# A change to a kernel

A Trainium2 kernel in raw Bass. Each change is traced through the code before it is run; then its result is given, and at the end why.

## The inputs

From the reference program:

~~~python
D_MODEL = 1024
BATCH = 1
SEQ = 512
DEPTH = 1
GRID_W = 64
CTX_LEN = 256
H_RET = 4
RET_DK = 128
RET_DV = 128
RET_W = H_RET * RET_DV
H_GDN = 4
GDN_DK = 128
GDN_DV = 128
GDN_W = H_GDN * GDN_DV
SHORT_CONV = 3
CHUNK = 128
ROPE_BASE = 10000.0
N_STATE = 2 * RET_W + 2 * GDN_W + 4 * H_GDN
N_QUERY = 2 * RET_W + 2 * GDN_W + 2 * D_MODEL
N_IN = N_STATE + N_QUERY
N_EXPERTS = 64
TOP_K = 8
N_GROUPS = 8
TOPK_GROUPS = 4
D_EXPERT = 256
D_SHARED = 256
ROUTED_SCALE = 2.5
EXPERT_BLOCK = 128
EPS = 1e-6
D_MIX = D_MODEL
CONV_CH = D_MIX // 2
CONV_WIDTH = 31
N_HEADS = 8
HEAD_DIM = (D_MIX - CONV_CH) // N_HEADS
ATTN_W = N_HEADS * HEAD_DIM
NA_ROWS = 8
NA_COLS = 16
QB_W = 16
KB_W = 32
N_EXPERTS_2 = 16
D_EXPERT_2 = 2048
EC_FACTOR = 2
N_MOD = 6
NEG_INF = -1e30
W_IN_COLS = 2 * CONV_CH + 3 * ATTN_W
_drawn_inputs = setup_inputs
def setup_inputs(seed=0):
    out = dict(first_inputs(seed))
    for name, value in second_inputs(seed + 1).items():
        if name != "x":
            out[name + "_2"] = value
    return out
def setup_inputs(seed=0):
    import zlib
    import numpy as np
    out = dict(_drawn_inputs(seed))
    spreads = {}
    factors = {'norm_mix_post': 3.65,
     'norm_ffn_post': 5.486,
     'ret_gn_w': 4.362,
     'gdn_norm_w': 4.1,
     'ctx_2': 3.268,
     'b_mod_2': 4.5,
     'norm_mix_g_2': 8.0,
     'conv_b_2': 8.0,
     'conv_ln_g_2': 8.0,
     'conv_ln_b_2': 8.0,
     'rpb_2': 8.0,
     'norm_ffn_g_2': 8.0}
    for name, (base, spread) in spreads.items():
        noise = np.random.default_rng([zlib.crc32(name.encode()), seed]).standard_normal(out[name].shape)
        drawn = base * np.exp(spread * noise) if base else spread * noise
        out[name] = jnp.asarray(drawn.astype(out[name].dtype))
    for name, factor in factors.items():
        out[name] = (out[name] * factor).astype(out[name].dtype)
    return out
~~~

## The kernel

This version passes the check below. Parts that the changes do not touch are left out, as marked.

~~~python
from contextlib import ExitStack
import concourse.bass as bass
import numpy as np
from concourse import mybir
ALU = mybir.AluOpType
ACT = mybir.ActivationFunctionType
F32 = mybir.dt.float32
I32 = mybir.dt.int32
U32 = mybir.dt.uint32
AX = mybir.AxisListType.X
EPS = 1e-6
NX, NC = 4, 2
# ... lines 13 to 54 left out
    cols, at = {}, 0
# ... lines 56 to 63 left out
        self.sem, self.unit, self.n, self.table, self.total = sem, unit, 0, {}, None
    def up(self, *step):
        self.n += self.unit
        assert self.total is None or self.n <= self.table[step], (step, self.n)
        if self.total is None:
            self.table[step] = self.n
        return self.sem, self.unit
    def at(self, *step):
        return self.sem, self.table[step] if self.total is not None else 0
# ... lines 73 to 93 left out
        self.arena, self.at, self.hi = arena, lo, hi
# ... lines 95 to 107 left out
class Kernel:
    W = 53100
    def __init__(self, nc, ctx, I, out):
        self.nc, self.I, self.out = nc, I, out
        self.S = Signals(nc, ctx)
        self.arena = ctx.enter_context(nc.sbuf_tensor("arena", [128, self.W], F32))
        self.ps = [ctx.enter_context(nc.psum_tensor(f"b{i}", [128, 512], F32)) for i in range(8)]
        cst = Area(self.arena, 0, self.W)
        self.CT = cst(NCONST)
        self.C = {k: self.CT[:, a:a + n] for k, (a, n) in CCOLS.items()}
# ... lines 118 to 125 left out
        self.base1 = cst.at
# ... lines 127 to 129 left out
        self.eps = self.tiny(1)
# ... lines 131 to 135 left out
        self.h2d2 = self.h2d.rearrange("t (h d) -> (t h) d", h=2)
        self.ovd = dram("ovd", [65, 1], I32)
        self.slotd = dram("slotd", [128, 130], I32)
    def area(self, lo, hi=None):
        return Area(self.arena, lo, hi or self.W)
    def tiny(self, n):
        self.small_at += n
        assert self.small_at <= 1024
        return self.small[:, self.small_at - n:self.small_at]
class Norm:
    def __init__(self, K, name, tiles, bufs, trash, ssc, dstT, banks, shared=True):
        self.shared = shared
        self.K, self.name, self.tiles, self.bufs, self.trash = K, name, tiles, bufs, trash
        self.ssc, self.dstT, self.banks = ssc, dstT, banks
        S = K.S
        self.mm, self.dve, self.act, self.pool = S("norm_mm"), S("norm_dve"), S("norm_act"), S("norm_pool")
# ... lines 152 to 158 left out
        e.activation(r, r, ACT.Sqrt, bias=self.K.eps, scale=1.0 / 1024).then_inc(*self.act.up(n, "rms", i))
    def scale(self, e, i):
# ... lines 161 to 223 left out
class Rows:
    def __init__(self, K, name, rows, gains, banks):
        self.K, self.name, self.rows, self.gains, self.banks = K, name, rows, gains, banks
        S = K.S
        self.mm, self.dve, self.act = S("rows_mm"), S("rows_dve"), S("rows_act")
    def spread(self, e, n):
        N = len(self.banks)
        _, j, sel, _, _ = self.rows[n]
        for h in range(2):
            i = 2 * n + h
            if i >= N:
                b = (i - N) // 2
                e.wait_ge(*(self.act if self.rows[b][3] is None else self.dve).at(self.name, b, (i - N) % 2))
            g, b = (2 * j + h) % 4, (2 * j + h) // 4
            r = slice(32 * g, 32 * g + 2)
            e.matmul(self.K.ps[self.banks[i % N]][:, :], self.K.C[sel][r, :], self.K.msb[r, b, :],
                     start=True, stop=True).then_inc(*self.mm.up(self.name, n, h))
# ... lines 241 to 247 left out
    def take_dve(self, e, n):
        dst, _, _, gain, plus = self.rows[n]
        if gain is not None:
            for h in range(2):
                cs = slice(h * 512, (h + 1) * 512)
# ... lines 253 to 261 left out
def first_rows(K):
    S, C, I, ps, msb = K.S, K.C, K.I, K.ps, K.msb
# ... lines 264 to 266 left out
    gains = ar(1024).rearrange("p (n d) -> p n d", n=1)
    ring = [ar(6144) for _ in range(3)]
    ss = K.tiny(6)
    piece = lambda k: ring[k // 3][:, (k % 3) * 2048:(k % 3 + 1) * 2048]
    came_w = [S.dma(f"modw{k}") for k in range(8)]
    came_c, came_c2, came_b, came_const = S.dma("cvec"), S.dma("cvec2"), S.dma("modb"), S.dma("consts")
    came_gain, came_x, came_cx = S.dma("gains"), S.dma("x"), S.dma("cx")
    mm, dve, act_ = S("first_mm"), S("first_dve"), S("first_act")
    rows = Rows(K, "first", [(S1c, 0, "selc", None, 0.0), (A1c, 1, "selc", 0, 1.0),
                             (S1x, 0, "selx", None, 0.0), (A1x, 1, "selx", 0, 1.0)], gains, range(3, 8))
# ... lines 277 to 279 left out
    K.norm1, K.first_mm = norm, mm
# ... lines 281 to 338 left out
def projections(K):
    S, C, I, ps, HT = K.S, K.C, K.I, K.ps, K.HT
    ar = K.area(K.keep1)
    K.FM = FM = ar(12 * 772).rearrange("p (b n) -> p b n", b=12)
    K.RK = RK = ar(3072).rearrange("p (t n) -> p t n", t=6)
    K.RV = RV = ar(3072).rearrange("p (t n) -> p t n", t=6)
    K.RQ = RQ = ar(2048).rearrange("p (t n) -> p t n", t=4)
    GABf = ar(96)
    K.GAB = GABf.rearrange("p (t n) -> p t n", t=6)
    K.keep2 = ar.at
# ... lines 349 to 355 left out
    K.lg, K.alog, K.dtb = lgs[:, 0:8], lgs[:, 8:16], lgs[:, 16:24]
    came_w = [S.dma("win0"), S.dma("win1")]
    came_ab, came_cw, came_lg = S.dma("wab"), S.dma("convw"), S.dma("decays")
    mm, dve, act_, pool_ = S("proj_mm"), S("proj_dve"), S("proj_act"), S("proj_pool")
    K.proj_act, K.proj_dve, K.proj_pool, K.came_lg = act_, dve, pool_, came_lg
    SC = 128.0 ** -0.5
    groups = []
    for ci, (kind, b0) in enumerate((("g", 0), ("v", 4), ("q", 8)), 1):
# ... lines 364 to 370 left out
    for ci, (kind, M, tiles) in enumerate((("rk", RK, 6), ("rv", RV, 6)), 4):
# ... lines 372 to 387 left out
        for i, (kind, ci, dst, where, _) in enumerate(groups):
# ... lines 389 to 412 left out
        kind, where = groups[i][0], groups[i][3]
        return 96 if kind == "ab" else where[2] if kind in ("abT", "g", "v", "q") else 512
    def take_act(e, i):
        e.wait_ge(*mm.at(i))
        e.activation(groups[i][2], ps[i % 8][:, 0:width(i)], ACT.Copy,
                     scale=SC if groups[i][0] == "rk" else 1.0).then_inc(*act_.up("out", i))
# ... lines 419 to 461 left out
    K.wrq, K.came_wrq = wr[0], came_w[0]
    K.rope_k = Rope(K, "k", RK)
    K.rope_q = Rope(K, "q", RQ)
# ... lines 465 to 467 left out
        C, S = K.C, K.S
# ... lines 469 to 489 left out
        S, I = K.S, K.I
        self.K, self.mring = K, mring
# ... lines 492 to 494 left out
        self.pieces = [(j, hf, k) for j in range(5) for hf in range(2) for k in range(8)]
        self.came = [S.dma("modp0"), S.dma("modp1")]
        self.came_b, self.out = S.dma("modbias"), S.dma("modout")
        self.mm, self.dve = S("modrow_mm"), S("modrow_dve")
# ... lines 499 to 537 left out
def by_heads(K):
    S, FM, ps = K.S, K.FM, K.ps
    ar = K.area(K.keep2)
    ar(128), ar(36)
    K.KT = KT = ar(3072).rearrange("p (h n) -> p h n", h=4)
    K.QT = QT = ar(2048).rearrange("p (h n) -> p h n", h=4)
    K.KM = KM = ar(3072).rearrange("p (t n) -> p t n", t=6)
    K.VM = VM = ar(3072).rearrange("p (t n) -> p t n", t=6)
    K.keep3 = ar.at
# ... lines 547 to 549 left out
    SC = 128.0 ** -0.5
    mm, dve, act_, pool_ = S("heads_mm"), S("heads_dve"), S("heads_act"), S("heads_pool")
    K.heads_mm, K.heads_dve, K.heads_act, K.heads_pool = mm, dve, act_, pool_
# ... lines 553 to 564 left out
        for i, (kind, t) in enumerate(groups):
# ... lines 566 to 587 left out
        kind, t = groups[i]
        if kind == "rq":
            return K.RQ[:, t, :], ps[i % 7][:, :]
        if kind in dst:
# ... lines 592 to 650 left out
    S, C, ps = K.S, K.C, K.ps
# ... lines 652 to 662 left out
    K.keep4 = ar.at
    ra = K.area(K.R0, K.R0 + 4096)
    K.RO = RO = ra(2048).rearrange("p (t n) -> p t n", t=4)
    K.GO = ra(2048).rearrange("p (t n) -> p t n", t=4)
# ... lines 667 to 669 left out
    K.LA = LA = K.tiny(48).rearrange("p (t n) -> p t n", t=6)
    K.BE = BE = K.tiny(48).rearrange("p (t n) -> p t n", t=6)
# ... lines 672 to 674 left out
    mm, dve, act_, pool_ = S("ret_mm"), S("ret_dve"), S("ret_act"), S("ret_pool")
    K.ret = (mm, dve, act_, pool_)
    orders = ((4, 5, 0, 1, 2, 3), (5, 4, 3, 2, 1, 0))
# ... lines 678 to 680 left out
    bank = {g: ps[i % 7] for i, g in enumerate(groups)}
# ... lines 682 to 735 left out
        e.activation(CD, lg, ACT.Exp, scale=128.0).then_inc(*act_.up("cd"))
# ... lines 737 to 745 left out
        e.activation(w1, w1, ACT.Exp, scale=-1.0).then_inc(*act_.up("exp"))
# ... lines 747 to 755 left out
        e.tensor_tensor(DT, DT, per_col(C["up"], 4), ALU.mult).then_inc(*dve.up("dt", 0))
# ... lines 757 to 825 left out
def delta_rule(K):
    S, C, ps = K.S, K.C, K.ps
# ... lines 828 to 838 left out
    rows = ModRows(K, mring, gw(512))
    mm, dve, act_, pool_ = S("gdn_mm"), S("gdn_dve"), S("gdn_act"), S("gdn_pool")
    K.gdn = (mm, dve, act_, pool_)
    K.modrows = rows
# ... lines 843 to 877 left out
    bank = {x: ps[i % 7] for i, x in enumerate(order)}
    before = {x: order[i - 7] for i, x in enumerate(order) if i >= 7}
# ... lines 880 to 913 left out
        kind, lv = u
# ... lines 915 to 1012 left out
    def act_large(e, n, ph):
        s, d, t = units[n]
        B = sets[n % 3]
        if ph == 0:
# ... lines 1017 to 1023 left out
            e.activation(B["ET"], B["ET"], ACT.Exp).then_inc(*act_.up(n, "ET"))
            e.wait_ge(*dve.at(n, "rest"))
            e.activation(B["neg"][:, 0:4], B["neg"][:, 0:4], ACT.Exp).then_inc(*act_.up(n, "tail"))
        elif ph == 2:
# ... lines 1028 to 1034 left out
            e.activation(h64(B["off"][half(d), :]), p[half(d), :, half(1 - d)], ACT.Copy).then_inc(*act_.up(n, "T"))
# ... lines 1036 to 1125 left out
                    e.tensor_copy(S_[d], p[:, :]).then_inc(*dve.up(n, "S"))
# ... lines 1127 to 1130 left out
                    e.tensor_tensor(S_[d], S_[d], p[:, :], ALU.add).then_inc(*dve.up(n, "S"))
# ... lines 1132 to 1167 left out
    def sp(e):
        all_of(e, *K.ret)
        for tick in range(ticks):
            if tick < len(rows.pieces):
                rows.sp(e, tick)
    return pe, dve_, act, pool, sp
def mixer_out(K):
    S, C, I, ps, HT, X = K.S, K.C, K.I, K.ps, K.HT, K.X
    RO, GO = K.RO, K.GO
    ar = K.area(K.keep1)
# ... lines 1178 to 1181 left out
    GT = ar(8192).rearrange("p (t n) -> p t n", t=4)
# ... lines 1183 to 1185 left out
    A1c, S1c = GT[:, 2, 1024:2048], GT[:, 3, 1024:2048]
    GZf, RGf = GZ.rearrange("p t n -> p (t n)"), RG.rearrange("p t n -> p (t n)")
    RYf, GYf = RYT.rearrange("p h n -> p (h n)"), GYT.rearrange("p h n -> p (h n)")
    K.KFc = KFc = RYf[:, 0:1024].rearrange("p (b n) -> p b n", b=4)
    K.VTc = VTc = RYf[:, 1024:2048].rearrange("p (t n) -> p t n", t=2)
    K.A1x, K.S1x = GYf[:, 0:1024], GYf[:, 1024:2048]
    cbufs = [GT[:, i, 1024:2048] for i in range(2)]
    K.ss2 = ss2 = K.tiny(20)
    K.H2T = K.area(K.base1)(4096).rearrange("p (k n) -> p k n", k=8)
    r1, r2, r3 = K.tiny(16), K.tiny(16), K.tiny(16)
    K.ssm = ssm = K.tiny(12)
# ... lines 1197 to 1200 left out
    MT = K.area(K.keep1)(4096).rearrange("p (k n) -> p k n", k=8)
    HTc = K.area(K.base1 + 4096)(2048).rearrange("p (k n) -> p k n", k=8)
    came_gnw, came_x, came_gain, came_rows = S.dma("gnw"), S.dma("xagain"), S.dma("gainsout"), S.dma("rows2")
    came_w = [S.dma(f"wout{i}") for i in range(3)]
    mm, dve, act_, pool_ = S("out_mm"), S("out_dve"), S("out_act"), S("out_pool")
# ... lines 1206 to 1212 stand in the diff
                               (K.A1x, 1, "selx", 0, 1.0)], gw2.rearrange("p (n d) -> p n d", n=1), range(4, 8))
    norm_c = Norm(K, "mix2c", [(cx[:, i, :], A1c, S1c, i * 128) for i in range(2)], cbufs, RGf[:, 0:1024],
# ... lines 1215 to 1218 left out
    K.norm2, K.rows_first2 = norm, rows2
    came_cx, came_gain2, K.came_h2 = S.dma("cx2"), S.dma("gains2"), S.dma("h2rows")
# ... lines 1221 to 1224 left out
    groups += [("mt", t, h) for t in range(4) for h in range(2)]
    bank = {g: ps[i % 8] for i, g in enumerate(groups)}
# ... lines 1227 to 1235 left out
    def sp(e):
# ... lines 1237 to 1239 left out
        for n in range(10):
            if n == 9:
                e.wait_ge(*mm.at("go", 3, 1))
# ... lines 1243 to 1255 stand in the diff
        rows.done(e)
        all_of(e, K.modrows.out)
        e.dma_start(K.msb, K.modd).then_inc(*came_rows.up())
        for t in range(4):
            if t == 3:
                e.wait_ge(*mm.at("wo", 3, 0))
# ... lines 1262 to 1264 left out
    def pe(e):
        all_of(e, *K.gdn[1:])
        all_of(e, K.modrows.dve)
        for i, g in enumerate(groups):
# ... lines 1269 to 1296 left out
            else:
                _, t, half = g
                e.wait_ge(*dve.at("merged", t, 1))
                for q in range(4):
                    x = e.transpose(p[:, hs(q)], GT[:, t, hs(half * 4 + q)], K.ident)
# ... lines 1302 to 1311 stand in the diff
        wo(e, 1)
        e.wait_ge(*act_.at("wo", 0, 1))
# ... lines 1314 to 1316 left out
        wo(e, 2)
        e.wait_ge(*act_.at("wo", 1, 1))
# ... lines 1319 to 1321 left out
        wo(e, 3)
# ... lines 1323 to 1326 left out
        e.wait_ge(*act_.at("wo", 3, 1))
        e.wait_ge(*act_.at("k", 1))
        rows2.spread(e, 2)
        rows2.spread(e, 3)
        e.wait_ge(*rows2.dve.at("block2", 3, 1))
        norm.transpose(e, 2)
# ... lines 1333 to 1340 stand in the diff
                x = e.matmul(ps[2 * t + c][:, :], MT[:, k, hs(t)], w[:, k, :], start=(k == 0), stop=(k == 7))
            x.then_inc(*mm.up("wo", t, c))
    def context(e, kind, i):
# ... lines 1344 to 1346 left out
        if (kind, i) == ("k", 0):
            e.wait_ge(*act_.at("wo", 2, 1))
# ... lines 1349 to 1361 left out
    def act(e):
        all_of(e, *K.gdn)
        for n in range(6):
            for t in range(4):
                e.wait_ge(*mm.at("gate", n, t))
                dst = (RG, GZ)[n][:, t, :] if n < 2 else GT[:, t, (n - 2) * 512:(n - 1) * 512]
                e.activation(dst, bank["gate", n, t][:, :], ACT.Silu if n < 2 else ACT.Sigmoid).then_inc(*act_.up("gate", n, t))
            if n == 1:
                e.wait_ge(*dve.at("sums"))
                e.activation(r2, r2, ACT.Sqrt, bias=K.eps, scale=1.0 / 128).then_inc(*act_.up("sqrt", 2))
                e.activation(r3, r3, ACT.Sqrt, bias=K.eps, scale=1.0 / 128).then_inc(*act_.up("sqrt", 3))
        for kind, dst in (("ryt", RYT), ("gyt", GYT)):
# ... lines 1374 to 1376 left out
        for t in range(4):
            e.wait_ge(*mm.at("mt", t, 0))
            e.activation(MT[:, 0:4, hs(t)], heads(bank["mt", t, 0][:, :]), ACT.Copy).then_inc(*act_.up("mt", t, 0))
# ... lines 1380 to 1384 left out
        for t in range(4):
            O = GT[:, t, 0:1024]
            for c in range(2):
                e.wait_ge(*mm.at("wo", t, c))
                e.activation(O[:, c * 512:(c + 1) * 512], ps[2 * t + c][:, :], ACT.Copy).then_inc(*act_.up("wo", t, c))
# ... lines 1390 to 1393 left out
            e.activation(ssm[:, t:t + 1], ssm[:, t:t + 1], ACT.Sqrt, bias=K.eps, scale=1.0 / 1024).then_inc(*act_.up("rms", t))
# ... lines 1395 to 1422 left out
    def dve_(e):
# ... lines 1424 to 1434 left out
        e.tensor_reduce(r3, q2, AX, ALU.add).then_inc(*dve.up("sums"))
# ... lines 1436 to 1446 left out
        for kind, dst in (("ryt", RYT), ("gyt", GYT)):
# ... lines 1448 to 1451 left out
        for t in range(4):
            for c in range(2):
                for kind, at in (("ro", 0), ("go", 1024)):
                    cs = slice(at + c * 512, at + (c + 1) * 512)
                    e.wait_ge(*mm.at(kind, t, c))
                    e.tensor_tensor(GT[:, t, cs], GT[:, t, cs], bank[kind, t, c][:, :], ALU.mult).then_inc(*dve.up(kind, t, c))
                cs = slice(c * 512, (c + 1) * 512)
# ... lines 1459 to 1461 left out
        for t in range(4):
            e.wait_ge(*mm.at("mt", t, 1))
            e.tensor_copy(MT[:, 4:8, hs(t)], heads(bank["mt", t, 1][:, :])).then_inc(*dve.up("mt", t, 1))
        e.wait_ge(*came_gain.at("out"))
# ... lines 1466 to 1509 left out
def off(ap):
    return bass.IndirectOffsetOnAxis(ap=ap, axis=0)
RANKS2 = 32
BLOCKS = 64 + RANKS2
MID = 48
MORE = 56
def experts(K):
    S, C, I, ps = K.S, K.C, K.I, K.ps
# ... lines 1518 to 1526 left out
    K.after_ring = ar.at
# ... lines 1528 to 1794 left out
    def top8(e):
# ... lines 1796 to 1810 left out
        e.tensor_tensor(o5, gj, gi, ALU.is_equal).then_inc(*dve.up("equal"))
# ... lines 1812 to 1829 left out
        for t in range(4):
            e.max_index(IX.bitcast(U32)[:, t * 8:t * 8 + 8], V8[:, t * 8:t * 8 + 8], CA[:, t, :]).then_inc(*dve.up("topi", t))
        e.wait_ge(*dve.now())
        e.tensor_copy(IXf, IX.bitcast(U32)).then_inc(*dve.up("topf"))
        e.wait_ge(*dve.now())
        e.tensor_tensor(o3(OH), per_col(C["iota64"], 32), per_row(IXf, 32, 64), ALU.is_equal).then_inc(*dve.up("onehot"))
# ... lines 1836 to 1850 left out
    def place(e):
        e.wait_ge(*mm.at("counts"))
# ... lines 1853 to 1864 left out
        e.tensor_scalar(H[0:64, :], C["iota64"][0:64, :], rcol, None, ALU.is_equal).then_inc(*dve.up("H"))
# ... lines 1866 to 1910 left out
        e.tensor_tensor(PSW, per_col(C["iota64"], 32), per_row(Pf, 32, 64), ALU.is_equal).then_inc(*dve.up("PS"))
# ... lines 1912 to 1914 left out
        for n in range(32):
            if n >= 12:
                e.wait_ge(*mm.at("table", n - 12))
            e.tensor_scalar(BS[n % 12], C["iota"], Bf[:, n:n + 1], None, ALU.is_equal).then_inc(*dve.up("BS", n))
        e.wait_ge(*mm.at("table", 31))
        e.tensor_copy(TB, ps[6][:, 0:160]).then_inc(*dve.up("TB"))
        e.wait_ge(*mm.at("table2"))
        e.tensor_scalar(E0, ps[7][:, 0:160], 0.0, 8192.0, ALU.is_equal, ALU.mult).then_inc(*dve.up("E0"))
        e.wait_ge(*dve.now())
        e.scalar_tensor_tensor(out=GI.bitcast(I32), in0=ps[7][:, 0:160], scalar=C["below"], in1=E0, op0=ALU.add, op1=ALU.add).then_inc(*dve.up("slots"))
    def dve_(e):
# ... lines 1926 to 1932 left out
        for i in range(N):
            if i == MID:
                ov_dve(e)
            e.wait_ge(*act_.at("silu", i))
            e.tensor_tensor(HD[i % 2], HD[i % 2], ps[i % 2][:, 128:256], ALU.mult).then_inc(*dve.up("hid", i))
            if i + 1 < N:
                tokens_dve(e, i + 1)
    def tokens_dve(e, i):
        e.wait_ge(*mm.at("xt", i))
        if i >= 2:
            e.wait_ge(*mm.at("gu", i - 2))
# ... lines 1944 to 1946 left out
    def gather(e, i):
        if i < N:
# ... lines 1949 to 1951 left out
            e.indirect_dma_start(XG[i % 6], None, K.h2d2, off(GI.bitcast(U32)[:, b:b + 1]), bounds_check=1023,
                                 oob_is_err=False).then_inc(*came_xg[i % 6].up(i))
    def pool(e):
# ... lines 1955 to 1964 left out
        for i in range(6):
# ... lines 1966 to 1972 stand in the diff
            if i >= 3:
                e.wait_ge(*yout[(i - 3) % 4].at(i - 3))
# ... lines 1975 to 1980 stand in the diff
    gcol, wcol = K.tiny(1), K.tiny(1)
    XG += [later(512), later(512)]
    xr, yb, hd, hdt = later(512), later(512), later(128), later(128)
    xtr = later(512).rearrange("p (c n) -> p c n", c=4)
    b_gu, b_dn, b_t, b_ht = ps[MID % 2], ps[(MID + 1) % 2], ps[6 + (MID + 1) % 2], ps[2 + MID % 2]
    def more(e):
        all_of(e, came_ov)
        return e.value_load(K.ovd[0:1, 0:1], min_val=1, max_val=MORE)
    counts = {}
    def ov_sp(e, k):
        freed(e, k, "gu")
        freed(e, k, "dn")
        if isinstance(e, Count):
            return
        counts["sp"] = n = more(e)
        e.dma_start(K.ovd[64:65, :], K.ovd[0:1, :]).then_inc(o["free"], 16)
        with e.Fori(0, n) as i:
# ... lines 1998 to 2001 left out
    def ov_end(e):
        if isinstance(e, Count):
            return
        e.wait_ge(o["free"], counts["sp"] * 16 + 16)
        e.dma_start(K.ovd[64:65, :], K.ovd[0:1, :]).then_inc(o["end"], 16)
    def ov_slots(e, gi, ws):
        e.dma_start(gcol.bitcast(I32), K.slotd[:, gi], allow_slow_non_contiguous=True).then_inc(o["idx"], 16)
        e.dma_start(wcol.bitcast(I32), K.slotd[:, ws], allow_slow_non_contiguous=True).then_inc(o["idx"], 16)
    def ov_first(e):
        if isinstance(e, Count):
# ... lines 2012 to 2025 stand in the diff
            e.wait_ge(*yout[last % 4].at(last))
            e.indirect_dma_start(K.yd[0], off(gcol.bitcast(U32)), yb, None, bounds_check=1023, oob_is_err=False,
                                 compute_op=ALU.add).then_inc(o["yw"], 16)
# ... lines 2029 to 2034 stand in the diff
        with e.Fori(0, more(e)) as i:
            e.wait_ge(o["xg"], i * 16 + 16)
            for c in range(4):
                x = e.transpose(b_t[:, hs(c)], xr[:, hs(c)], K.ident)
# ... lines 2039 to 2045 left out
            x.then_inc(o["gu"], 1)
# ... lines 2047 to 2054 left out
    def ov_dve(e):
        if isinstance(e, Count):
            return
        with e.Fori(0, more(e)) as i:
# ... lines 2059 to 2066 left out
    def ov_act(e):
        if isinstance(e, Count):
            return
        with e.Fori(0, more(e)) as i:
            e.wait_ge(o["gu"], i + 1)
# ... lines 2072 to 2074 left out
def combine(K):
    S, ps, X = K.S, K.ps, K.X
    at = K.area(K.keep1 + 8192)
    late = K.area(K.keep1 + 28672)
# ... lines 2079 to 2096 left out
    def act(e):
        begin(e)
        for t in range(4):
# ... lines 2100 to 2104 left out
            e.activation(r, r, ACT.Sqrt, bias=K.eps, scale=1.0 / 1024).then_inc(*act_.up("rms", t))
# ... lines 2106 to 2146 left out
def projections2(K):
# ... lines 2148 to 2173 left out
    def sp(e):
        for ci in range(5):
# ... lines 2176 to 2181 left out
            if ci == 2:
                e.dma_start(cw, I["convw_2"]).then_inc(*came_cw.up())
                e.dma_start(lnr, I["lnr_2"]).then_inc(*K.came_ln.up())
                e.dma_start(gain, I["gains_2"][:, 1, :]).then_inc(*came_gain.up("second"))
# ... lines 2186 to 2258 left out
def attention(K):
# ... lines 2260 to 2344 left out
    def spread(e, n):
        e.wait_ge(*dve.at("p", n))
        if n:
            copied(e, n - 1)
        for part in range(3):
            for k in range(4):
                j = part * 4 + k
                x = e.transpose(ps[3 + part][:, hs(k)], SB[n % 2][:, j // 6, hs(j % 6)], K.ident)
            x.then_inc(*mm.up("spread", n, part))
# ... lines 2354 to 2381 left out
    def act(e):
        all_of(e, *K.proj2)
        for n in range(20):
            if n < 16:
                if n >= 2:
                    e.wait_ge(*mm.at("spread", n - 2, 2))
# ... lines 2388 to 2406 left out
            if n == 5:
                e.wait_ge(*dve.at("var"))
                e.activation(v4, v4, ACT.Sqrt, bias=K.eps, scale=1.0 / 512).then_inc(*act_.up("std"))
# ... lines 2410 to 2412 left out
    def dve_(e):
        all_of(e, *K.proj2)
        for n in range(20):
            if n < 16:
                t = n % 4
                if n >= 2:
                    e.wait_ge(*mm.at("spread", n - 2, 2))
                e.wait_ge(*mm.at("scores", n))
                for i in range(2):
                    h = 2 * (n // 4) + i
                    e.wait_ge(*pool_.at("valid", h))
                    e.tensor_tensor(SB[n % 2][:, i, 0:512].rearrange("p (m n) -> p m n", m=8),
                                    ps[i][:, :].rearrange("p (m n) -> p m n", m=8),
                                    RPB[h % 4][:, 6 - 2 * t:14 - 2 * t, :], ALU.add).then_inc(*dve.up("bias", n, i))
# ... lines 2427 to 2456 left out
def mixer_out2(K):
    S, ps, X = K.S, K.ps, K.X
    YAT, YCT, YM, wo = K.YAT, K.YCT, K.YM, K.wo
# ... lines 2460 to 2476 left out
    def pe(e):
        all_of(e, *K.att)
        for i, g in enumerate(groups):
# ... lines 2480 to 2485 left out
            else:
# ... lines 2487 to 2489 left out
                for k in range(4):
                    e.matmul(p[:, :], YAT[:, k, hs(t)], wo[c][:, 4 + k, :], start=(k == 0), stop=False)
# ... lines 2492 to 2494 left out
                for k in range(4):
                    x = e.matmul(p[:, :], YCT[:, k, hs(t)], wo[c][:, k, :], start=False, stop=(k == 3))
# ... lines 2497 to 2523 left out
    def dve_(e):
# ... lines 2525 to 2529 left out
        for g in groups[4:]:
            _, t, c = g
            cs = slice(c * 512, (c + 1) * 512)
            e.wait_ge(*mm.at(*g))
            e.tensor_tensor(otmp[c], ps[bank(g)][:, :], K.G1[:, cs], ALU.mult).then_inc(*dve.up(*g))
            e.wait_ge(*dve.now())
            e.tensor_tensor(X[:, t, cs], X[:, t, cs], otmp[c], ALU.add).then_inc(*dve.up("x", t, c))
            if c:
                norm.scale(e, t)
# ... lines 2539 to 2547 left out
def experts2(K):
    S, C, I, ps, X = K.S, K.C, K.I, K.ps, K.X
    early = K.area(K.base1)
    slots = [early(4096) for _ in range(4)]
    ar = K.area(early.at)
    assert K.H2b is not None and early.at == K.keep1 + 10240
    HID = ar(1024).rearrange("p (c n) -> p c n", c=2)
    SIL = ar(1024).rearrange("p (c n) -> p c n", c=2)
    HT2 = [ar(1024).rearrange("p (c n) -> p c n", c=8) for _ in range(2)]
    Y2 = [ar(512) for _ in range(2)]
    ST = [ar(512) for _ in range(2)]
    assert ar.at <= K.keep1 + 16504
    ar = K.area(K.after2)
# ... lines 2561 to 2564 left out
    ID16, W16, IDP = ar(16), ar(16), ar(8)
    gfin, G2h, tokens = ar(1024), ar(512), K.msb.rearrange("p b n -> p (b n)")[:, 0:512]
    held = slots.pop()
# ... lines 2568 to 2573 stand in the diff
    came = [S.dma(f"ring{i}") for i in range(NR)]
    came_xg = [S.dma("xs0"), S.dma("xs1")]
    sent = S.dma("out")
    mm, dve, act_, pool_ = S("ec_mm"), S("ec_dve"), S("ec_act"), S("ec_pool")
    norm = K.norm_f
# ... lines 2579 to 2592 stand in the diff
    reused = {g: late[i - 7] for i, g in enumerate(late) if i >= 7}
    def opened(e):
        all_of(e, *K.mix2)
        K.rows_b2.done(e)
    def sp(e):
        all_of(e, *K.att)
        e.dma_start(K.wrt2, I["w_rt_2"].rearrange("p k n -> p (k n)")).then_inc(*K.came_wr2.up())
        for i, (kind, n, q, *part) in enumerate(pieces):
            if i == 3:
                opened(e)
                e.dma_start(tokens, I["tokens_2"]).then_inc(*came_gf.up("tokens"))
# ... lines 2604 to 2610 left out
            if i == 5:
                e.wait_ge(*pool_.at("g2h", 1))
            if i == 6:
                e.wait_ge(*mm.at("route", 3))
            if i >= NR:
                e.wait_ge(*mm.at("piece", pieces[i - NR]))
            cs = slice(part[0] * 2048, part[0] * 2048 + 2048) if part else slice(0, 4096)
            e.dma_start(slots[i % NR][:, cs], source[kind][n, q][:, cs]).then_inc(*came[i % NR].up("w", i))
# ... lines 2619 to 2628 left out
    def pe(e):
# ... lines 2630 to 2641 left out
        x.then_inc(*mm.up("columns"))
        e.wait_ge(*dve.at("columns"))
# ... lines 2644 to 2652 stand in the diff
                        e.wait_ge(*dve.at("hidT", n, 0))
                    elif n:
                        e.wait_ge(*dve.at("hidT", n - 1, 1))
                    e.wait_ge(*dve.at("hid", n, 1))
# ... lines 2657 to 2670 stand in the diff
        for half in range(2):
            if q:
                e.wait_ge(*dve.at("add", 2 * q - 2, 3, half))
# ... lines 2674 to 2684 stand in the diff
                    e.wait_ge(*dve.at("hid", n - 1, 1))
                for kb in (2 * two, 2 * two + 1):
                    for u in range(4):
                        c, hf, at_w = u // 2, u % 2, (kb % 2) * 2048 + u * 512
# ... lines 2689 to 2700 stand in the diff
                c, hi, j = fb // 8, (fb % 8) // 4, fb % 4
                for hf in range(2):
                    x = e.matmul(p[64 * hf:64 * hf + 64, :], H[:, c * 4 + j, hi * 64:hi * 64 + 64],
                                 w[:, i * 1024 + hf * 512:i * 1024 + hf * 512 + 512],
                                 start=(fb == 0), stop=(fb == 15), skip_group_check=True)
            x.then_inc(*mm.up("piece", u))
    def back(e, n):
        e.wait_ge(*dve.at("st", n))
        e.wait_ge(*dve.at("y", n))
        for t in range(4):
            for hf in range(2):
                if n >= 14:
                    if (n, t, hf) in reused:
# ... lines 2714 to 2719 stand in the diff
                    e.wait_ge(*dve.at("add", n - 1, 3, hf))
                    if n % 2 == 1:
                        e.wait_ge(*(dve if hf else act_).at("tokens", n // 2))
                else:
                    e.wait_ge(*(dve if hf else act_).at("tokens", 0))
                r = slice(64 * hf, 64 * hf + 64)
# ... lines 2726 to 2731 stand in the diff
        for n in range(17):
            if n < 16:
                if n:
                    e.wait_ge(*dve.at("hid", n - 1, 1))
                e.wait_ge(*mm.at("piece", ("g", n, 3)))
                for c in range(2):
# ... lines 2738 to 2743 stand in the diff
            e.activation(XG[t % 2], X[:, t, :], ACT.Square, accum_out=r).then_inc(*act_.up("sq", t))
            e.wait_ge(*act_.now())
            e.activation(r, r, ACT.Sqrt, bias=K.eps, scale=1.0 / 1024).then_inc(*act_.up("rms", t))
    def tokens_act(e, q):
        if q >= 2:
            e.wait_ge(*mm.at("piece", ("u", 2 * q - 3, 3)))
        e.wait_ge(*mm.at("tokens", q, 0))
        e.activation(XS[q % 2][:, 0:4, :], heads(ps[6][:, :]), ACT.Copy).then_inc(*act_.up("tokens", q))
    def tokens_dve(e, q):
        if q >= 2:
            e.wait_ge(*mm.at("piece", ("u", 2 * q - 3, 3)))
        e.wait_ge(*mm.at("tokens", q, 1))
        e.tensor_copy(XS[q % 2][:, 4:8, :], heads(ps[7][:, :])).then_inc(*dve.up("tokens", q))
    def dve_(e):
# ... lines 2758 to 2771 left out
        for i in range(8):
            top, ix = TOPV[:, 8 * i:8 * i + 8], IXr.bitcast(U32)[:, 8 * i:8 * i + 8]
# ... lines 2774 to 2779 left out
        e.tensor_copy(IXf, IXr.bitcast(U32)).then_inc(*dve.up("indices"))
        e.wait_ge(*mm.at("columns"))
        e.tensor_copy(IDP.bitcast(I32), ps[6][:, 32:40]).then_inc(*dve.up("pairs"))
        e.tensor_copy(ID16, ps[6][:, 0:16]).then_inc(*dve.up("id16"))
        e.tensor_copy(W16, ps[6][:, 16:32]).then_inc(*dve.up("columns"))
# ... lines 2785 to 2806 stand in the diff
                    e.tensor_copy(HT2[n % 2][:, c * 4:c * 4 + 4, :], heads(ps[5][:, :])).then_inc(*dve.up("hidT", n, c))
            if n > 0:
                q = n - 1
                for t in range(4):
                    for hf in range(2):
                        o = X[:, t, hf * 512:(hf + 1) * 512]
                        e.wait_ge(*mm.at("back", q, t, hf))
# ... lines 2814 to 2817 left out
                        final(e, t - 2)
            if n % 2 and n < 15:
# ... lines 2820 to 2825 stand in the diff
        e.reciprocal(r, r).then_inc(*dve.up("rms", t))
        e.wait_ge(*dve.now())
        e.wait_ge(*came_gf.end())
        e.scalar_tensor_tensor(out=X[:, t, :], in0=X[:, t, :], scalar=r, in1=gfin, op0=ALU.mult, op1=ALU.mult).then_inc(*dve.up("final", t))
    def pool(e):
        opened(e)
        e.wait_ge(*norm.pool.at("ffn2", "row", 3))
        for o in range(2):
            r = slice(64 * o, 64 * o + 64)
            e.tensor_copy(G2h[r, :], K.G2[r, o * 512:(o + 1) * 512]).then_inc(*pool_.up("g2h", o))
# ... lines 2836 to 2838 left out
        for q in range(8):
            if q >= 2:
                e.wait_ge(*mm.at("tokens", q - 2, 1))
            e.indirect_dma_start(XG[q % 2], None, K.h2d, off(IDP.bitcast(U32)[:, q:q + 1])).then_inc(*came_xg[q % 2].up(q))
    return pe, dve_, act, pool, sp
def build(nc, I, out):
    ctx = ExitStack()
    with ctx:
# ... lines 2847 to 2849 left out
        for i in range(5):
            for stage in stages:
                stage[i](Count())
# ... lines 2853 to 2874 left out
def layouts(i):
# ... lines 2876 to 2890 left out
    A["gains"] = rows(f("norm_mix_pre")[0], f("norm_mix_post")[0], f("norm_ffn_pre")[0], f("norm_ffn_post")[0])
# ... lines 2892 to 2906 left out
    wo = kq(f("w_o")[0])
    A["w_o"] = np.stack([wo[:, :, :512], wo[:, :, 512:]]).reshape(2, 128, 4096)
# ... lines 2909 to 2911 left out
    def gu(g, u):
        g, u = (m.reshape(-1, 8, 128, 2, 128) for m in (g, u))
        return np.stack([g, u], 4).reshape(-1, 8, 128, 512).transpose(0, 2, 1, 3)
    A["w_gus"] = gu(f("w_sh_gate"), f("w_sh_up"))[0]
    A["w_gu"] = gu(f("w_gate")[0], f("w_up")[0])
# ... lines 2917 to 2935 left out
    wo = kq(f("w_out_2")[0])
    A["w_out_2"] = np.stack([wo[:, :, :512], wo[:, :, 512:]])
    A["w_rt_2"] = kp(f("w_router_2")[0])
    pieces = lambda m, n: m.reshape(16, 4, n, 128, -1).transpose(0, 1, 3, 2, 4).reshape(16, 4, 128, 4096)
# ... lines 2940 to 2952 left out
~~~

## The check

Each version is built for the chip and then run in the instruction-level simulator with its race detector on. The run must end, and the outputs must be finite and agree with the reference within bounds. A version can fail by a data race, a semaphore race, a deadlock, NaN or inf, wrong values, a read of memory that it has not written, or a refusal by the build. The simulator fills memory that was never written with NaN and refuses most reads of bytes that still belong to an earlier tile.

## Change 1, to the kernel above

~~~diff
--- before.py
+++ after.py
@@ -1206,7 +1206,7 @@
     K.mix = (mm, dve, act_, pool_)
     K.came_rows = came_rows
     chunks = [I["w_in"][c] for c in range(6, 12)] + [I["w_ro"], I["w_go"], I["w_o"][0], I["w_o"][1]]
-    gains = GT[:, :, 1024:2048]
+    gains = K.area(K.base1)(4096).rearrange("p (t n) -> p t n", t=4)
     rows = Rows(K, "out", [(K.G1, 2, "selx", 1, 0.0), (K.S2, 3, "selx", None, 0.0), (K.A2, 4, "selx", 2, 1.0),
                            (K.G2, 5, "selx", 3, 0.0)], gains, range(3, 8))
     rows2 = Rows(K, "block2", [(S1c, 0, "selc", None, 0.0), (A1c, 1, "selc", 0, 1.0), (K.S1x, 0, "selx", None, 0.0),
@@ -1243,13 +1243,13 @@
             elif n >= 3:
                 e.wait_ge(*mm.at("gate", n - 3, 3))
             e.dma_start(wr[n % 3], chunks[n]).then_inc(*came_w[n % 3].up(n))
+            if n == 8:
+                e.dma_start(gains, I["gains"]).then_inc(*came_gain.up("out"))
             if n == 4:
                 e.wait_ge(*dve.at("sums"))
                 e.dma_start(X, I["x"].rearrange("(t p) d -> p t d", p=128)).then_inc(*came_x.up("again"))
                 e.dma_start(cx, I["ctx_2"].rearrange("(t p) d -> p t d", p=128)).then_inc(*came_cx.up("block2"))
         e.dma_start(wr[1], I["w_in_2"][3]).then_inc(*came_w[1].up("k"))
-        e.wait_ge(*mm.at("mt", 3, 1))
-        e.dma_start(gains, I["gains"]).then_inc(*came_gain.up("out"))
         e.wait_ge(*pool_.at("gy", 1))
         e.wait_ge(*dve.at("ry", 1))
         e.dma_start(gw2, I["gains_2"][:, 0, :]).then_inc(*came_gain2.up("first"))
@@ -1302,10 +1302,13 @@
             x.then_inc(*mm.up(*g))
         e.wait_ge(*act_.at("mt", 3, 0))
         e.wait_ge(*dve.at("mt", 3, 1))
-        for n in range(4):
-            rows.spread(e, n)
+        rows.spread(e, 0)
+        rows.spread(e, 1)
+        wo(e, 0, (0,))
+        rows.spread(e, 2)
+        rows.spread(e, 3)
+        wo(e, 0, (1,))
         rows.done(e)
-        wo(e, 0)
         e.wait_ge(*came_rows.at())
         rows2.spread(e, 0)
         rows2.spread(e, 1)
@@ -1333,8 +1336,8 @@
         for t in range(2):
             context(e, "v", t)
         norm.transpose(e, 3)
-    def wo(e, t):
-        for c in range(2):
+    def wo(e, t, cs=(0, 1)):
+        for c in cs:
             e.wait_ge(*came_w[(8 + c) % 3].at(8 + c))
             w = wr[(8 + c) % 3].rearrange("p (k n) -> p k n", k=8)
             for k in range(8):
@@ -1966,7 +1969,7 @@
             gather(e, i)
         ov_first(e)
         for i in range(N):
-            if i == MID - 3:
+            if i == MID - 1:
                 ov_pool(e, (i - 1) // 3 * 3)
             gather(e, i + 6)
             e.wait_ge(*act_.at("y", i))
@@ -1975,6 +1978,8 @@
             b = blocks[i][1]
             e.indirect_dma_start(K.yd[i % 3], off(GI.bitcast(U32)[:, b:b + 1]), Y[i % 4], None, bounds_check=1023,
                                  oob_is_err=False, compute_op=ALU.add).then_inc(*yout[i % 4].up(i))
+        if not isinstance(e, Count):
+            e.wait_ge(o["xg"], counts["pool"] * 16 + 16)
     o = {n: S("o_" + n).sem for n in ("idx", "w", "xg", "xt", "xc", "gu", "si", "hm", "ht", "hc", "dn", "yc", "yw", "free", "end")}
     came_ov = S.dma("ovn")
     pdump, pdump2 = K.tiny(1), K.tiny(1)
@@ -2012,14 +2017,15 @@
             return
         all_of(e, came_ov)
         ov_slots(e, slice(1, 2), slice(65, 66))
+        e.wait_ge(o["idx"], 32)
+        ov_rows(e)
+    def ov_rows(e):
+        e.indirect_dma_start(xr, None, K.h2d2, off(gcol.bitcast(U32)), bounds_check=1023, oob_is_err=False).then_inc(o["xg"], 16)
     def ov_pool(e, last):
         if isinstance(e, Count):
             return
-        with e.Fori(0, more(e)) as i:
-            e.wait_ge(o["idx"], i * 32 + 32)
-            e.tensor_tensor(pdump, C["below"], C["below"], ALU.add)
-            e.drain()
-            e.indirect_dma_start(xr, None, K.h2d2, off(gcol.bitcast(U32)), bounds_check=1023, oob_is_err=False).then_inc(o["xg"], 16)
+        counts["pool"] = n = more(e)
+        with e.Fori(0, n) as i:
             e.wait_ge(o["yc"], i + 1)
             e.tensor_tensor(pdump, C["below"], C["below"], ALU.add)
             e.drain()
@@ -2029,6 +2035,10 @@
             e.wait_ge(o["yw"], i * 16 + 16)
             e.tensor_tensor(pdump2, C["below"], C["below"], ALU.add).then_inc(o["free"], 16)
             ov_slots(e, bass.ds(i + 2, 1), bass.ds(i + 66, 1))
+            e.wait_ge(o["idx"], i * 32 + 64)
+            e.tensor_tensor(pdump, C["below"], C["below"], ALU.add)
+            e.drain()
+            ov_rows(e)
     def ov_pe(e):
         if isinstance(e, Count):
             return
@@ -2568,6 +2578,7 @@
     slots += [ar(4096), held, K.arena[:, K.R0:K.R0 + 4096], K.H2Tf]
     NR = len(slots)
     m4, v4 = K.tiny(4), K.tiny(4)
+    spare = [K.tiny(1), K.tiny(1)]
     AE = SIL[0:16, 0, :]
     ss2 = K.ss2
     came_gf, kept = S.dma("late2"), S.dma("h2rows2")
@@ -2579,14 +2590,16 @@
     pieces = []
     for n in range(17):
         if n < 16:
-            pieces += [(kind, n, q) for q in range(4) for kind in "gu"]
+            pieces += [(kind, n, q) for q in range(3 if n == 15 else 4) for kind in "gu"]
         if n > 0:
             pieces += [("d", n - 1, q) for q in range(4)]
+        if n == 15:
+            pieces += [("g", 15, 3), ("u", 15, 3)]
     pieces[-1:] = [("d", 15, 3, i) for i in range(2)]
     at = {u: i for i, u in enumerate(pieces)}
     source = {"g": I["w_gate_2"], "u": I["w_up_2"], "d": I["w_down_2"]}
     sums = [ps[4]] * 15 + [ps[0]]
-    free_banks = (6, 7, 2, 3, 1, 5, 4)
+    free_banks = (6, 7, 2, 3, 1, 4, 5)
     late = [(n, t, hf) for n in (14, 15) for t in range(4) for hf in range(2)]
     back_to = {(n, t, hf): ps[6 + hf] for n in range(14) for t in range(4) for hf in range(2)}
     back_to.update({g: ps[free_banks[i % 7]] for i, g in enumerate(late)})
@@ -2644,9 +2657,11 @@
         tokens_T(e, 0)
         for n in range(17):
             if n < 16:
-                gate_up(e, n)
+                gate_up(e, n, range(3 if n == 15 else 4))
             if 0 < n < 16:
                 down(e, n - 1)
+            if n == 15:
+                gate_up(e, 15, (3,))
             if n < 16:
                 for c in range(2):
                     if c:
@@ -2657,14 +2672,11 @@
                     for j in range(4):
                         x = e.transpose(ps[5][:, hs(j)], HID[:, c, hs(j)], K.ident)
                     x.then_inc(*mm.up("hidT", n, c))
-            if 0 < n < 15:
+            if 0 < n < 16:
                 back(e, n - 1)
             if n % 2 and n < 15:
                 tokens_T(e, (n + 1) // 2)
-        last_down = [u for u in pieces if u[:2] == ("d", 15)]
-        down(e, 15, last_down[:1])
-        back(e, 14)
-        down(e, 15, last_down[1:])
+        down(e, 15)
         back(e, 15)
     def tokens_T(e, q):
         e.wait_ge(*came_xg[q % 2].at(q))
@@ -2674,11 +2686,11 @@
             for j in range(4):
                 x = e.transpose(ps[6 + half][:, hs(j)], XG[q % 2][:, hs(half * 4 + j)], K.ident)
             x.then_inc(*mm.up("tokens", q, half))
-    def gate_up(e, n):
+    def gate_up(e, n, twos):
         q = n // 2
         e.wait_ge(*act_.at("tokens", q))
         e.wait_ge(*dve.at("tokens", q))
-        for two in range(4):
+        for two in twos:
             for kind, b in (("g", 0), ("u", 2)):
                 w = weights(e, (kind, n, two))
                 if two == 0 and n:
@@ -2689,12 +2701,12 @@
                         x = e.matmul(ps[b + c][64 * hf:64 * hf + 64, :], XS[q % 2][:, kb, (n % 2) * 64:(n % 2) * 64 + 64],
                                      w[:, at_w:at_w + 512], start=(kb == 0), stop=(kb == 7), skip_group_check=True)
                 x.then_inc(*mm.up("piece", (kind, n, two)))
-    def down(e, n, us=None):
+    def down(e, n):
         H, p = HT2[n % 2], sums[n]
         e.wait_ge(*dve.at("hidT", n, 1))
         if 0 < n < 15:
             e.wait_ge(*dve.at("y", n - 1))
-        for u in us or [u for u in pieces if u[:2] == ("d", n)]:
+        for u in [u for u in pieces if u[:2] == ("d", n)]:
             w, q = weights(e, u), u[2]
             for i in range(2 * u[3], 2 * u[3] + 2) if len(u) > 3 else range(4):
                 fb = 4 * q + i
@@ -2714,6 +2726,7 @@
                         e.wait_ge(*dve.at("add", *reused[n, t, hf]))
                     else:
                         e.wait_ge(*dve.at("add", 13, 3, 1))
+                        e.wait_ge(*dve.at("hidT", 15, (t + 1) // 4))
                 elif t:
                     e.wait_ge(*dve.at("add", n, t - 1, hf))
                 elif n:
@@ -2726,6 +2739,7 @@
                 e.matmul(back_to[n, t, hf][:, :], ST[n % 2][r, hs(t)], Y2[n % 2][r, :], start=True, stop=True).then_inc(*mm.up("back", n, t, hf))
     def act(e):
         opened(e)
+        e.activation(spare[0], K.eps, ACT.Exp).then_inc(*act_.up("table", 0))
         e.wait_ge(*dve.at("shifted"))
         e.activation(EXf, EXf, ACT.Exp).then_inc(*act_.up("exp"))
         tokens_act(e, 0)
@@ -2738,6 +2752,7 @@
                     e.activation(SIL[:, c, :], ps[c][:, :], ACT.Silu).then_inc(*act_.up("silu", n, c))
             if n % 2 and n < 15:
                 tokens_act(e, (n + 1) // 2)
+        e.activation(spare[1], K.eps, ACT.Sqrt, bias=K.eps, scale=1.0 / 1024).then_inc(*act_.up("table", 1))
         for t in range(4):
             r = ss2[:, 12 + t:13 + t]
             e.wait_ge(*dve.at("add", 15, t, 1))
@@ -2785,22 +2800,14 @@
         e.wait_ge(*came_gf.end())
         tokens_dve(e, 0)
         for n in range(17):
-            if n < 16:
-                e.wait_ge(*mm.at("piece", ("u", n, 3)))
-                if n:
-                    e.wait_ge(*mm.at("hidT", n - 1, 1))
-                for c in range(2):
-                    e.wait_ge(*act_.at("silu", n, c))
-                    e.tensor_tensor(HID[:, c, :], SIL[:, c, :], ps[2 + c][:, :], ALU.mult).then_inc(*dve.up("hid", n, c))
-            if n > 0:
-                q = n - 1
-                if q >= 2:
-                    e.wait_ge(*mm.at("back", q - 2, 3, 1))
-                else:
-                    e.wait_ge(*pool_.at("g2h", 1))
-                e.tensor_scalar(ST[q % 2], tokens, ID16[:, q:q + 1], W16[:, q:q + 1], ALU.is_equal, ALU.mult).then_inc(*dve.up("st", q))
-                e.wait_ge(*mm.at("piece", [u for u in pieces if u[:2] == ("d", q)][-1]))
-                e.tensor_tensor(Y2[q % 2], sums[q][:, :], G2h, ALU.mult).then_inc(*dve.up("y", q))
+            if n == 15:
+                weighted(e, 14)
+                hidden(e, 15)
+            else:
+                if n < 16:
+                    hidden(e, n)
+                if n > 0:
+                    weighted(e, n - 1)
             if n < 16:
                 for c in range(2):
                     e.wait_ge(*mm.at("hidT", n, c))
@@ -2820,6 +2827,21 @@
                 tokens_dve(e, (n + 1) // 2)
         final(e, 2)
         final(e, 3)
+    def hidden(e, n):
+        e.wait_ge(*mm.at("piece", ("u", n, 3)))
+        if n:
+            e.wait_ge(*mm.at("hidT", n - 1, 1))
+        for c in range(2):
+            e.wait_ge(*act_.at("silu", n, c))
+            e.tensor_tensor(HID[:, c, :], SIL[:, c, :], ps[2 + c][:, :], ALU.mult).then_inc(*dve.up("hid", n, c))
+    def weighted(e, q):
+        if q >= 2:
+            e.wait_ge(*mm.at("back", q - 2, 3, 1))
+        else:
+            e.wait_ge(*pool_.at("g2h", 1))
+        e.tensor_scalar(ST[q % 2], tokens, ID16[:, q:q + 1], W16[:, q:q + 1], ALU.is_equal, ALU.mult).then_inc(*dve.up("st", q))
+        e.wait_ge(*mm.at("piece", [u for u in pieces if u[:2] == ("d", q)][-1]))
+        e.tensor_tensor(Y2[q % 2], sums[q][:, :], G2h, ALU.mult).then_inc(*dve.up("y", q))
     def final(e, t):
         r = ss2[:, 12 + t:13 + t]
         e.wait_ge(*act_.at("rms", t))
~~~

### Trace

1. Hunks in order.
 - mixer_out: `gains` moves from `GT[:, :, 1024:2048]` to `K.area(K.base1)(4096)`.
 - SP: the gains DMA moves to n == 8, and the wait on `mm.at("mt", 3, 1)` goes.
 - PE: `wo` of tile 0 is split between spreads (banks 0, 1 against 3 to 7).
 - experts pool: `ov_pool` starts at MID - 1. The `xr` gather moves into `ov_first` and to the end of each trip, with a last wait on `o["xg"]`.
 - experts2: two spare columns with table-warming activations, the last g/u pair after `d` 14, swapped banks 4 and 5, `back(14)` earlier, an added `hidT` wait, and `hidden`/`weighted` reordered at n = 15.

2. Who owns base1 when gains land? experts2 asserts `early.at == K.keep1 + 10240` after 4 × 4096 columns, so keep1 = base1 + 6144. That fits an HT of 8 × 768 columns. Gains take the first 4096. HT is read by the gate matmuls for chunks 0 to 5. At n = 8 the branch `elif n >= 3` waits for `mm.at("gate", 5, 3)`, the last gate matmul, and only then come chunk 8 and gains. HTc starts at base1 + 4096 and only touches the edge.

3. The other side is `K.H2T`, also at base1 with 4096 columns. It is filled after `norm.transpose` on PE. Gains are read by `take_dve` for rows 0, 2 and 3. PE runs `rows.done(e)` before `rows2.spread(e, 0)` and before the norm transposes that follow. The body of `done` is left out; by its use on SP ahead of overwriting `K.msb` it covers the takes. DVE still waits for `came_gain.at("out")` first.

4. What did the removed `mt` wait also cover? Only `gw2` follows directly, and `gy` 1 and `ry` 1 are still waited for. The place of `gw2` is left out. Those two waits fit `gw2`, whose readers they are. The msb DMA stands behind `rows.done`, which follows the mt matmuls. No printed line shows a lost protection.

5. Banks in the split. Spreads 0 and 1 use i = 0..3, banks 3, 4, 5, 6. `wo(0,(0,))` writes bank 0. Spread 2 uses bank 7 and then bank 3 after `dve.at("out", 0, 0)`. Spread 3 uses bank 4 after row 0 half 1 and bank 5 after row 1's act half 0. `wo(0,(1,))` writes bank 1. Both banks are empty of mt work through the waits on `act mt 3,0` and `dve mt 3,1`, whose engines run in order. MT is complete at the same point. Could act wait for wo before taking row 1? The lines between mt and wo on act are left out, but row 1's take had to precede wo before the change as well, because PE ran every spread first. The `mm` order of wo 0,0 and wo 0,1 is unchanged.

6. Overflow, entry. With i = 47, `last` = 46 // 3 * 3 = 45. Scatters 0..46 have been issued, and the latest on `yd[0]` is 45, so `yout[1].at(45)` is the right wait. The next `yd[0]` scatter is 48, after the overflow loop's own `yw` wait.

7. Can the later entry deadlock? Pool now needs `act.at("y", 46)` before the loop, where 44 sufficed. DVE enters at MID = 48, after `hid` 47 and tokens 48. Gathers up to 52 have been issued, and Y 47 needs only yout 43. If act does y(i - 1) in trip i, y 46 is finished before 48. The lag itself is in left-out lines, so this remains a risk, not a finding.

8. Overflow counts. `ov_first` raises idx by 32, waits for 32 and gathers, so xg = 16. Trip 0: PE waits xg ≥ 16, pool waits yc ≥ 1, scatters, waits yw ≥ 16, loads column 2 and 66 (idx 64), waits `0*32+64` = 64 and gathers (xg 32). Middle trip i = 5: idx reaches 32 × 7 = 224 and the wait is 5*32+64 = 224. Last trip n - 1: xg ends at 16(n + 1), which is exactly the final wait. The full increment stands before each use of gcol, as the Trainium skill's DMA page asks of dependent DMAs.

9. Does the new gather overwrite live `xr`? It follows `yc` i + 1, which ends the chain starting from PE's transposes of xr. gcol is reloaded only after yw. Columns reach at most 57 and 121 of 130. The surplus gather reads a column that was loaded before too, with the bound of 1023 skipping empty slots. Early use of `xr`: XG[4] and XG[5] come from the same `later` area and are gathered just before. Any initial fill of xr is in left-out lines.

10. Pieces at n = 15: g/u 0..2, d 14 0..3, g 15 3, u 15 3. PE runs `gate_up(15, range(3))`, `down(14)`, `gate_up(15,(3,))`, the same order. Slots number 3 + 4 = 7, and SP's wait on `pieces[i - NR]` follows PE order. The open groups in banks 0 to 3 do not share a bank with ps[4], so `down(14)`'s start clears nothing of theirs.

11. DVE at n = 15: `weighted(14)` needs back 12 (PE n = 13) and piece d 14 3, both ahead of PE's wait on `hid` 15. Then `hidden(15)`, hidT 15, adds 14. PE: hidT 15, then `back(14)` with st and y 14. No cycle. ST[0]/Y2[0] were last read by back 12. HT2[1] was last read by down 13, which `y` 13 waited for.

12. Banks of `back(14)`: 6, 7, 2, 3, 1, 4, 5, 6. Banks 2, 3, 1 are free after `hid 15,1` (which follows silu), and 4 after y 14. Bank 5 holds hidT 15 half 1. At t = 3, hf = 0 the added wait is `(3 + 1)//4` = 1, so DVE has read it. The eighth waits for add 14,0,0. For n = 15 the banks are 7, 2, 3, 1, 4, 5, 6, 7, each behind `reused`; sums[15] is ps[0], in neither list. Down 15 overwrites ps[0] after hidT 15,1, so after silu 15.

13. Spares: both are [128,1] SBUF columns fed by `K.eps`, which earlier Sqrt calls read. Exp(1e-6) and Sqrt are finite. Two more columns of `tiny` are small growth. Nobody reads them.

14. Weighing: no fault appears in the printed lines. The riskiest access is `back(14)` into bank 5, closed by `e.wait_ge(*dve.at("hidT", 15, (t + 1) // 4))`. Left over are act's lag before the overflow loop and the first contents of `xr`, both unseen. The forecast is a pass.

Verdict before the run: it passes the check (chance of passing: 78 in 100).

### Result

The version passed the check. It also gave the right result on a Trainium2 chip.

## Why change 1 passed

A near version failed with a data race:

~~~text
PsumBankConflict: PSUM bank conflict (core 0): PE WRITE(b5) and the earlier DVE READ(b5) both use PSUM bank 5, partitions 0-31, and nothing orders them: the earlier instruction is DVE instruction #1494 and engine PE is only synchronized with DVE instructions through #1493.
Prior Instruction I-14429 : DVE TensorCopy wait:S[ec_mm]>=354 out=[dt.float32@arena_set+33865:[[53100, 128], [1, 512]]] in=[dt.float32@b5_set:[[512, 128], [1, 512]]]  update:S[ec_dve]++1
[cut]
~~~

From that version to this one:

~~~diff
--- before.py
+++ after.py
@@ -2600,5 +2600,5 @@
     source = {"g": I["w_gate_2"], "u": I["w_up_2"], "d": I["w_down_2"]}
     sums = [ps[4]] * 15 + [ps[0]]
-    free_banks = (6, 7, 2, 3, 1, 5, 4)
+    free_banks = (6, 7, 2, 3, 1, 4, 5)
     late = [(n, t, hf) for n in (14, 15) for t in range(4) for hf in range(2)]
     back_to = {(n, t, hf): ps[6 + hf] for n in range(14) for t in range(4) for hf in range(2)}
~~~

The easiest place to break is `back(14)`. It now runs right after the transposes of `HID` into `ps[5]`, and its eight products go through `free_banks`.

In this version the order is 6, 7, 2, 3, 1, 4, 5, 6, so bank 5 belongs to t = 3, hf = 0. There `e.wait_ge(*dve.at("hidT", 15, (t + 1) // 4))` gives index 1, and DVE's second copy out of `ps[5]` is complete. Bank 4, now used at t = 2, hf = 1, is `sums[14]`, which `e.wait_ge(*dve.at("y", n))` has freed.

The near version had the same wait with the order `(6, 7, 2, 3, 1, 5, 4)`. Bank 5 then fell on t = 2, hf = 1, where (2 + 1) // 4 = 0 covers only the first copy. The message fits exactly: a PE write of b5 against a DVE TensorCopy reading b5, #1494, with PE synchronized only through #1493. The message names no step, but the code makes #1494 likely `hidT` 15, 1.

The kernel before the change used bank 5 at the same place safely, because `down(e, 15, last_down[:1])` came first and waits for `dve.at("hidT", n, 1)`.

The deciding rule is in the message and the Trainium skill's PSUM page: two engines on one bank and quadrant need an order. The near version on a chip is not run.

The trace in hindsight. The forecast was right. Step 12 decided it: it listed banks 6, 7, 2, 3, 1, 4, 5, 6 and closed bank 5 with index 1 at t = 3, hf = 0, and bank 4 with `y` 14. Steps 3, 5, 7 and 9 leaned on left-out lines: the body of `done`, act's order between `mt` and `wo`, act's lag before the overflow loop, and the first contents of `xr`. The pass shows no fault from these in the simulated run, and the chip gave the right result.

To carry over. When a PE step is moved ahead of one whose wait it relied on, map each product to its PSUM bank and evaluate the new wait's index at the exact trip that first writes the bank still being read.
